# A change to a kernel

A Trainium2 kernel in raw Bass. Each change is traced through the code before it is run; then its result is given, and at the end why.

## The inputs

From the reference program:

~~~python
D_MODEL = 1024
BATCH = 1
SEQ = 256
DEPTH = 2
GRID_W = 64
CTX_LEN = 256
N_EVEN = (DEPTH + 1) // 2
N_ODD = DEPTH // 2
HEAD_DIM = 64
ATTN_HEADS = (D_MODEL // 2) // HEAD_DIM
ATTN_KV_HEADS = ATTN_HEADS // 4
ATTN_GROUP = ATTN_HEADS // ATTN_KV_HEADS
WINDOW = 128
ATTN_BLOCK = 128
ROPE_BASE = 10000.0
HGRN_EXPAND = 128
HGRN_WIDTH = D_MODEL // 2
HGRN_HEADS = HGRN_WIDTH // HGRN_EXPAND
HGRN_DK = HGRN_EXPAND
HGRN_DV = HGRN_EXPAND
CHUNK = 64
RET_HEADS = 4
RET_DK = D_MODEL // RET_HEADS
RET_DV = 2 * RET_DK
RET_BASE = 10000.0
FFN_HIDDEN = -(-8 * D_MODEL // (3 * 256)) * 256
A_Q = ATTN_HEADS * HEAD_DIM
A_KV = ATTN_KV_HEADS * HEAD_DIM
EVEN_PARTS = (('a_q', A_Q), ('a_k', A_KV), ('a_v', A_KV), ('b_q', HGRN_WIDTH), ('b_ff', HGRN_WIDTH),
              ('b_fb', HGRN_WIDTH), ('b_i', HGRN_WIDTH), ('b_g', HGRN_WIDTH))
EVEN_IN = A_Q + 2 * A_KV + 5 * HGRN_WIDTH
EVEN_OUT = A_Q + HGRN_HEADS * HGRN_DV
ODD_OUT = RET_HEADS * RET_DV
EPS = 1e-6
DN_HEADS = 8
def setup_inputs(seed=0):
    out = dict(first_inputs(seed))
    for name, value in second_inputs(seed + 1).items():
        if name != "x":
            out[name + "_2"] = value
    return out
def setup_inputs(seed=0):
    import zlib
    import numpy as np
    out = dict(_drawn_inputs(seed))
    spreads = {}
    factors = {'norm_g': 4.031,
     'attn_qk_norm_g': 8.0,
     'attn_sink': 8.0,
     'hgrn_out_norm_g': 8.0,
     'hgrn_lb': 8.0,
     'norm_mix_2': 4.818,
     'dn_norm_2': 7.643,
     'swa_q_norm_2': 8.0,
     'swa_k_norm_2': 8.0,
     'swa_sinks_2': 3.885,
     'norm_ffn_2': 3.041,
     'ffn_conv_b_2': 5.245}
    for name, (base, spread) in spreads.items():
        noise = np.random.default_rng([zlib.crc32(name.encode()), seed]).standard_normal(out[name].shape)
        drawn = base * np.exp(spread * noise) if base else spread * noise
        out[name] = jnp.asarray(drawn.astype(out[name].dtype))
    for name, factor in factors.items():
        out[name] = (out[name] * factor).astype(out[name].dtype)
    return out
~~~

## The kernel

This version passes the check below. Parts that the changes do not touch are left out, as marked.

~~~python
from contextlib import ExitStack
import numpy as np
import concourse.bass as bass
from concourse import mybir
F32 = mybir.dt.float32
I32 = mybir.dt.int32
U8 = mybir.dt.uint8
ALU = mybir.AluOpType
ACT = mybir.ActivationFunctionType
AXX = mybir.AxisListType.X
P = 128
D = 1024
KD = D // P
# ... lines 14 to 20 stand in the diff
EVEN_HEADS, HD = 8, 64
# ... lines 22 to 25 left out
RING = 2
# ... lines 27 to 75 left out
F_COLS = {}
# ... lines 77 to 82 left out
class Plan:
# ... lines 84 to 91 stand in the diff
    def add(self, stage, engine):
        self.own[stage].append(self.jobs)
# ... lines 94 to 99 left out
    def free_jobs(self, stage, n, engine="A"):
        self.start(stage)
        for _ in range(n):
            self.add(stage, engine)
    def weights(self, stage, jobs_per_tile, engine="A"):
        self.start(stage)
        for n in jobs_per_tile:
            for j in range(n):
                self.add(stage, engine[j % len(engine)])
            self.tile_used()
# ... lines 110 to 123 stand in the diff
                    self.tile_used()
            if after and p:
# ... lines 126 to 155 stand in the diff
            a.start(name)
            for n in jobs:
                for left in range(n, 0, -1):
                    a.add(name, engine[(n - left) % len(engine)])
# ... lines 160 to 166 stand in the diff
    a.free_jobs("even_qkT", 2 * NT)
# ... lines 168 to 173 left out
    tiles("ffn0", (("ffn0", [4] * 11),), "AAVV")
    a.pairs("down0", 2)
    a.free_jobs("norm2", 1)
    tiles("odd", (("ret_q", [4, 4]), ("ret_k", [4, 4]), ("ret_v", [4] * 4), ("ret_g", [2] * 4)))
    a.free_jobs("ret_oT", KD)
    a.pairs("ret_out", 1)
    a.free_jobs("norm3", 1)
# ... lines 181 to 187 stand in the diff
        a.weights(f"swa_k@{l}", [2])
# ... lines 189 to 207 left out
def need(eng, sem, value):
    if isinstance(value, int) and value <= 0:
        return
    eng.wait_ge(sem, value)
# ... lines 212 to 216 left out
        self.eng, self.sem, self.n = eng, sem, 0
    def link(self, ins):
        self.n += 1
        ins.then_inc(self.sem, 1)
        self.eng.wait_ge(self.sem, self.n)
class Cursor:
    def __init__(self):
        self.n = 0
    def next(self):
        self.n += 1
        return self.n - 1
def first_then_second_block(nc, a, out):
    pl = make_plan()
    DEPTH2 = a["w_in_2"].shape[0]
    with ExitStack() as ctx:
        def sb(name, shape, dt=F32):
            return ctx.enter_context(nc.sbuf_tensor(name, shape, dt))
        def sem(name):
            return ctx.enter_context(nc.semaphore(name))
        x = sb("x", [P, 2, KD, 256])
# ... lines 237 to 259 stand in the diff
            assert at + n <= ARENA, (at, shape)
            v = arena[:, at:at + n]
            if len(shape) == 1:
                return v
            names = "abcd"[:len(shape)]
            return v.rearrange(f"p ({' '.join(names)}) -> p {' '.join(names)}", **dict(zip(names, shape)))
        def const(name):
            lo, hi = F_COLS[name]
            return fconst[:, lo:hi]
        ident, ones, tri = const("ident"), const("ones"), const("tri")
        def over(v, shape):
            return v.to_broadcast(shape)
# ... lines 272 to 280 stand in the diff
        x_tok = cat
        A0 = 14336
        qk_raw, v_raw = view(A0, 4, 640), view(A0 + 2560, 4, 128)
# ... lines 284 to 290 stand in the diff
        h_kk = [view(A0 + 4096 + 512 * d, 512) for d in range(2)]
# ... lines 292 to 305 stand in the diff
        sqT, skT = view(13312, 8, 256), view(15360, 256)
# ... lines 307 to 311 left out
        dL, dT, dTT, dQ, dY = ([view(B0 + 1024 * j + 512 * c, 4, 128) for c in range(2)] for j in range(5))
# ... lines 313 to 320 stand in the diff
        dab = st[:, 328:360].rearrange("p (t n) -> p t n", t=2)
        pos_i = sb("pos_i", [P, 2], I32)
        ident_in, masks_in = sem("ident_in"), sem("masks_in")
# ... lines 324 to 330 stand in the diff
        acc_full, acc_a, acc_v = sem("acc_full"), sem("acc_emptied_by_scalar"), sem("acc_emptied_by_vector")
        vcol_ps, vcol_sb, cond_e, cond_ready = sem("vcol_ps"), sem("vcol_sb"), sem("cond_e"), sem("cond_ready")
        dve_chain, act_chain = sem("dve_chain"), sem("act_chain")
        setup_done = sem("setup_done")
        ang_ready, rope_ready = sem("ang_ready"), sem("rope_ready")
# ... lines 336 to 341 left out
        lb_x, lb_e = sem("lb_x"), sem("lb_e")
# ... lines 343 to 359 left out
        def wcols(w, lo, hi):
            return w.rearrange("(k p) n -> p k n", p=P)[:, :, lo:hi]
# ... lines 362 to 383 stand in the diff
                    sp.wait_ge(acc_full if kind == "job" else w_part, n)
                width = at = sum(q.shape[2] for q in parts)
                for p in reversed(parts):
                    k, n = p.shape[1], p.shape[2]
# ... lines 388 to 398 stand in the diff
                load(wcols(ew, lo, hi))
# ... lines 400 to 432 left out
            for l in range(DEPTH2):
# ... lines 434 to 444 left out
                up(a["w_up_2"][l])
# ... lines 446 to 452 stand in the diff
                             obuf[:, :, 256 * p:256 * p + 256]).then_inc(out_stored, 16)
# ... lines 454 to 461 stand in the diff
            def weights(width, k=KD):
                t = tile.next()
                slot = t % RING
                pe.wait_ge(w_in[slot], 32 * (t // RING + 1))
                return ring[:, slot, 0:k * width].rearrange("p (k n) -> p k n", k=k)
# ... lines 467 to 471 left out
            def bank():
                n = job.next()
                if n >= 4:
                    emptied(n - 3, pl.who[n - 4])
                return acc[:, n % 4, :]
            def done(stage, n):
                emptied(pl.own[name_of(stage)][n - 1] + 1, pl.who[pl.own[name_of(stage)][n - 1]])
            def stage(name):
                assert (job.n, tile.n) == (pl.job[name_of(name)], pl.tile[name_of(name)]), name
# ... lines 481 to 517 left out
            def down(src, groups, width, ready, after=lambda p: None):
                for p in range(4):
                    banks = [bank() for _ in range(PAIR)]
                    at = 0
                    for g, n in enumerate(groups):
                        w = weights(256, n)
                        for f, b in enumerate(banks):
# ... lines 525 to 529 left out
                            if g == len(groups) - 1:
                                ins.then_inc(acc_full, 1)
                        if g < len(groups) - 1:
                            ins.then_inc(w_part, 1)
                        at += n
                    after(p)
            def transposed(src, tiles, blocks=1, first=0, last=KD):
                for k in range(first * blocks, last * blocks, blocks):
                    b = bank()
                    for q in range(blocks):
                        for j, i in enumerate(tiles):
# ... lines 541 to 583 stand in the diff
                pe.wait_ge(norm_add, 6 * use + 6)
                nc.tensor.matmul(b[:, 0:width], ones, n_sum[:, 0:width], start=True, stop=False)
                pe.wait_ge(norm_sq, KD * use + KD)
                nc.tensor.matmul(b[:, 0:width], ones, n_sq[1][:, 0:width], start=False, stop=True).then_inc(acc_full, 1)
                fresh[0] = use
# ... lines 589 to 612 left out
# ... lines 613 to 622 stand in the diff
            for _ in range(3):
# ... lines 624 to 629 stand in the diff
                b = bank()
                for j in range(4):
                    ins = nc.tensor.transpose(b[:, P * j:P * (j + 1)], qk_p[i][:, P * j:P * (j + 1)], ident)
                ins.then_inc(acc_full, 1)
                b = bank()
                nc.tensor.transpose(b[:, 0:P], qk_p[i][:, 512:640], ident).then_inc(acc_full, 1)
# ... lines 636 to 712 left out
            def param(l):
                assert job.n == pl.job[f"param@{l}"]
                pe.wait_ge(lrow_in, l * 80 + 80)
                for j, n in enumerate((112, 88)):
                    b = bank()
                    nc.tensor.transpose(b[:, 0:n], prow[0:n, j, :], ident[0:n, 0:n]).then_inc(acc_full, 1)
# ... lines 719 to 723 left out
            for lo in (256, 256, 0, 0):
# ... lines 725 to 730 stand in the diff
# ... lines 731 to 913 left out
# ... lines 914 to 934 stand in the diff
                act.dma_start(erow[:, lo:lo + n], src.to_broadcast([P, n])).then_inc(even_in, 16)
            act.dma_start(pos_i[:, :], a["positions_2"][0].rearrange("(t p) -> p t", p=P),
                          allow_slow_non_contiguous=True).then_inc(pos_in, 16)
            def evac(dst, width, func=ACT.Copy, rows_=P, shape=None, first=0, signal=True, **kw):
                if first == 0:
                    job.now = pl.following("A", job.n)
                    job.n = job.now + 1
                    act.wait_ge(acc_full, job.now + 1)
# ... lines 943 to 950 left out
            def stage(name):
# ... lines 952 to 972 stand in the diff
# ... lines 973 to 993 left out
            def shifted(use, width):
                for k in range(KD):
                    act.wait_ge(norm_h, KD * use + k + 1)
                    at = 24 * (use % 2) + k
                    m = mb[:, use // 2 % 2]
                    if width == 512:
                        nc.scalar.activation(hT[:, k, 0:256], hT[:, k, 0:256], ACT.Identity, bias=m[:, 1, at:at + 1])
                    nc.scalar.activation(hT[:, k, 256:512], hT[:, k, 256:512], ACT.Identity,
                                         bias=m[:, 0, at:at + 1]).then_inc(h_ready, 1)
            def norm(use, width, name, after):
                squares(use, both if width == 512 else latent, lambda f: emptied_by_vector(after, f + 1))
                stage(name)
                inverse_rms(width)
                shifted(use, width)
            def attention(base, n, blocks, sink, S, PT, fill):
                for u in range(n + 2):
# ... lines 1010 to 1016 left out
                    if u >= 2:
# ... lines 1018 to 1020 left out
                        nc.scalar.activation(PT[u % 2][:, 0:w], mx[:, 2, 0:w], ACT.Copy).then_inc(att_pt, 1)
# ... lines 1022 to 1037 stand in the diff
            stage("xT")
# ... lines 1039 to 1052 stand in the diff
                mod_after("even")
# ... lines 1054 to 1059 left out
            exp_ln()
# ... lines 1061 to 1066 stand in the diff
            for d in range(2):
# ... lines 1068 to 1070 left out
            for i in BOTH:
                evac(hv[:, i, :], 512)
                mod_after("even")
# ... lines 1074 to 1079 stand in the diff
                evac(ekT[:, P * i:P * (i + 1)], P)
# ... lines 1081 to 1141 left out
            def table(h):
                act.dma_start(r_D[:, h % 2], a["const_ret"][h]).then_inc(dtab_in[h % 2], 16)
# ... lines 1144 to 1156 left out
            for c in range(4):
# ... lines 1158 to 1163 stand in the diff
# ... lines 1164 to 1184 left out
            for l in range(DEPTH2):
# ... lines 1186 to 1300 left out
                for b in range(KF):
# ... lines 1302 to 1304 left out
                    nc.scalar.activation(g_buf[:, b % 2, 0:256], c_buf[:, b % 2, :], ACT.Silu).then_inc(ff_silu, 1)
# ... lines 1306 to 1312 left out
        def _(dve):
# ... lines 1314 to 1321 stand in the diff
            def job_done(name, n):
                dve.wait_ge(acc_a, pl.emptied("A", pl.own[name_of(name)][n - 1] + 1))
            def filled(name, n):
                job = pl.own[name_of(name)][n - 1]
                dve.wait_ge(acc_full, job + 1)
                return acc[:, job % 4, :]
            def rep(v, axis, shape):
                return v.unsqueeze(axis).to_broadcast(shape)
# ... lines 1330 to 1354 stand in the diff
                                            ALU.add, ALU.mult))
            def add_square(use, f, width):
                dve.wait_ge(norm_sq, KD * use + f + 1)
                if f > 1:
                    dve.wait_ge(norm_add, 6 * use + f - 1)
                V.tensor_tensor(n_sum[:, 0:width], n_sum[:, 0:width], n_sq[f % 2][:, 0:width], ALU.add).then_inc(norm_add, 1)
            def scaled_x(use, width):
                dve.wait_ge(norm_rs, use + 1)
                for k in range(KD):
                    if width == 512:
                        V.scalar_tensor_tensor(hT[:, k, 0:256], x[:, 0, k, :], ab[:, use, 1, k:k + 1], n_rs[:, 0:256],
                                               ALU.mult, ALU.mult)
                    V.scalar_tensor_tensor(hT[:, k, 256:512], x[:, 1, k, :], ab[:, use, 0, k:k + 1],
                                           n_rs[:, width - 256:width], ALU.mult, ALU.mult).then_inc(norm_h, 1)
# ... lines 1369 to 1401 left out
            def rotate(dst1, dst2, v1, v2, t1, t2, both, cos, sin):
                V.tensor_tensor(t1[0], both, cos, ALU.mult)
                link(V.tensor_tensor(t2[0], both, sin, ALU.mult))
# ... lines 1405 to 1413 stand in the diff
            for bits in (8, 12):
                step = 2.0 ** (2 - bits - 6 * (bits == 12))
# ... lines 1416 to 1421 left out
            dve.wait_ge(ident_in, 16)
            dve.wait_ge(const_in, 16)
# ... lines 1424 to 1430 left out
            link(V.tensor_scalar(a_cos, a_sin, float(np.pi / 2), None, ALU.add))
# ... lines 1432 to 1458 stand in the diff
                link(V.tensor_tensor(qk_t1, qk_raw[:, i, :], qk_raw[:, i, :], ALU.mult))
# ... lines 1460 to 1466 left out
            for i in BOTH:
# ... lines 1468 to 1492 left out
                    V.tensor_tensor(qp[:, v, :, 32:64], c4[:, hs, 1, :], s4[:, hs, 0, :], ALU.add)
# ... lines 1494 to 1501 stand in the diff
                      lambda u: erow[:, 256 + u % 8:257 + u % 8], eS,
# ... lines 1503 to 1514 left out
            def forget_gates(h):
                for d in range(2):
                    f = hf[d][:, h, :]
                    job_done("even_bf", HG * d + h + 1)
                    V.tensor_scalar(f, f, f_a[:, h:h + 1], f_b[:, h:h + 1], ALU.mult, ALU.add).then_inc(hg_f, 1)
# ... lines 1520 to 1584 left out
            for h in range(HG):
# ... lines 1586 to 1591 left out
                for d in range(2):
# ... lines 1593 to 1596 left out
                    if h and d == 0:
# ... lines 1598 to 1612 stand in the diff
# ... lines 1613 to 1620 left out
                    for j in range(2):
# ... lines 1622 to 1624 left out
                        else:
                            job_done(name, 4 * t + j + 1)
# ... lines 1627 to 1633 stand in the diff
            residual("down0", (1, 0), 2, 512)
# ... lines 1635 to 1642 stand in the diff
                    V.tensor_tensor(rt_c, v, cos, ALU.mult)
# ... lines 1644 to 1651 left out
            for h in range(RET):
# ... lines 1653 to 1655 left out
                for s2 in range(2):
                    dve.wait_ge(ret_s, 2 * h + s2 + 1)
                    V.tensor_tensor(r_P[:, h % 2, 2 * s2:2 * s2 + 2, :], mx[:, s2, :].rearrange("p (s t) -> p s t", s=2),
                                    r_D[:, h % 2, 2 * s2:2 * s2 + 2, :], ALU.mult).then_inc(ret_p, 1)
                for t in range(2):
# ... lines 1661 to 1663 left out
                    V.scalar_tensor_tensor(g, mx[:, 2 + t, :], st[:, 408 + n:409 + n], g,
# ... lines 1665 to 1671 stand in the diff
# ... lines 1672 to 1853 left out
~~~

## The check

Each version is built for the chip and then run in the instruction-level simulator with its race detector on. The run must end, and the outputs must be finite and agree with the reference within bounds. A version can fail by a data race, a semaphore race, a deadlock, NaN or inf, wrong values, a read of memory that it has not written, or a refusal by the build. The simulator fills memory that was never written with NaN and refuses most reads of bytes that still belong to an earlier tile.

## Change 1, to the kernel above

~~~diff
--- before.py
+++ after.py
@@ -14,7 +14,6 @@
 NT = 4
 CTX, LAT, BOTH = (0, 1), (2, 3), (0, 1, 2, 3)
 EPS = 1e-6
-MOD_CHUNKS = 12
 FF = 2816
 KF = FF // P
 FF_SPLIT = (11, 11)
@@ -84,8 +83,8 @@
     def __init__(self):
         self.jobs, self.tiles, self.parts = 0, 0, 0
         self.job, self.tile, self.own = {}, {}, {}
-        self.chunks = {}
-        self.done = []
+        self.slab_jobs = []
+        self.done, self.done_job = [], []
         self.who = ""
     def start(self, stage):
         self.job[stage], self.tile[stage], self.own[stage] = self.jobs, self.tiles, []
@@ -110,14 +109,22 @@
     def tile_used(self):
         self.tiles += 1
         self.done.append(("job", self.jobs))
+        self.done_job.append(self.jobs)
+    def part_used(self):
+        self.tiles += 1
+        self.parts += 1
+        self.done.append(("part", self.parts))
+        self.done_job.append(self.jobs)
+    def slab_tiles(self, stage, n):
+        self.start(stage)
+        for _ in range(n):
+            self.part_used()
     def pairs(self, stage, groups, after=None):
         self.start(stage)
         for p in range(4):
             for g in range(groups):
                 if g < groups - 1:
-                    self.tiles += 1
-                    self.parts += 1
-                    self.done.append(("part", self.parts))
+                    self.part_used()
                 else:
                     self.add(stage, "V")
                     self.add(stage, "V")
@@ -126,30 +133,14 @@
                 self.free_jobs(f"{after}{p - 1}", 1)
         if after:
             self.free_jobs(f"{after}3", 1)
-MOD_START = [("A", 0), ("X", 0), ("A", 1), ("B", 0), ("A", 2), ("N", 0), ("B", 1), ("A", 3), ("B", 2), ("B", 3)]
-MOD_FIRST, MOD_LAST = 4, 4 * MOD_CHUNKS
-MOD_AFTER_JOB = {"even": (11, 18, 20, 22, 24, 26, 28, 30), "ffn0": tuple(range(1, 44, 2)),
-                 "odd": tuple(range(8, 36, 2))}
-def mod_conds(n):
-    return 2 if n < 2 * MOD_CHUNKS else 1
-def mod_steps(n):
-    return sum(KD * mod_conds(c) for c in range(MOD_FIRST, n))
+MOD_GROUPS = [(layer, g) for layer in range(4) for g in range(3)]
+MOD_AFTER_JOB = {"even": tuple(range(12, 28)), "ffn0": tuple(range(44)), "odd": tuple(range(8, 36))}
 def make_plan():
     a = Plan()
-    for kind, n in MOD_START:
-        if kind == "A":
-            a.weights(f"modA{n}", [1])
-        elif kind == "B":
-            a.free_jobs(f"modB{n}", 1)
-        elif kind == "X":
-            a.free_jobs("xT", KD)
-        else:
-            a.free_jobs("norm0", 1)
-    chunk = iter(range(MOD_FIRST, MOD_LAST))
-    def mod(tile):
-        n = next(chunk)
-        a.chunks.setdefault(tile, []).append(n)
-        a.free_jobs(f"mod{n}", 1)
+    a.slab_tiles("modA", 2)
+    a.free_jobs("xT", KD)
+    a.free_jobs("norm0", 1)
+    a.slab_tiles("modA2", 2)
     def tiles(where, stages, engine="A"):
         job = 0
         for name, jobs in stages:
@@ -160,7 +151,7 @@
                     if left == 1:
                         a.tile_used()
                     if job in MOD_AFTER_JOB.get(where, ()):
-                        mod(a.tiles - (left == 1))
+                        a.slab_jobs.append(a.jobs)
                     job += 1
     tiles("even", (("even_q", [4]), ("even_k", [4]), ("even_v", [4]), ("even_bq", [HG]), ("even_bf", [HG, HG]),
                    ("even_bi", [4]), ("even_bg", [4])))
@@ -181,7 +172,7 @@
     a.weights("ffn1", [4] * 11, "AAVV")
     a.free_jobs("param@0", 2)
     a.pairs("down1", 2)
-    assert next(chunk, None) is None
+    assert len(a.slab_jobs) == KD * (len(MOD_GROUPS) - 1)
     for l in range(2):
         a.free_jobs(f"norm@{l}", 1)
         a.weights(f"swa_q@{l}", [2, 2])
@@ -237,23 +228,20 @@
         hT = sb("hT", [P, KD, NT * P])
         ring = sb("ring", [P, RING, WT])
         gate = sb("gate", [P, 2, D])
-        ybuf = sb("ybuf", [P, 2, 512])
         fconst = sb("fconst", [P, F_WIDTH])
         bconst = sb("bconst", [P, 2048], U8)
         vcols = sb("vcols", [P, 256])
         modc = sb("modc", [P, 4, 2, 48])
         mb = sb("mb", [P, 2, 2, 48])
         ab = sb("ab", [P, 8, 2, KD])
-        mod_w = sb("mod_w", [P, 2, 2, 512])
-        shared = sb("shared", [P, 1024])
-        mod_acc = shared[:, :].rearrange("p (c n) -> p c n", c=2)
-        brow, pcols = shared[:, 520:808], shared[:, 808:1024]
-        cond = sb("cond", [P, 2, KD, 2])
+        mod_w = sb("mod_w", [P, 2, 2048])
+        mod_rows = sb("mod_rows", [P, 512])
+        brow, pcols = sb("brow", [P, 288]), sb("pcols", [P, 216])
+        cond = sb("cond", [P, KD, 32])
         st = sb("st", [P, 512])
         erow = sb("erow", [P, 264])
-        dg = sb("dg", [P, 2, 512])
         eps = sb("eps", [P, 1])
-        ARENA = 24320
+        ARENA = 24064
         arena = sb("arena", [P, ARENA])
         def view(at, *shape):
             n = int(np.prod(shape))
@@ -272,9 +260,10 @@
         acc = ctx.enter_context(nc.psum_tensor("acc", [P, 4, 512], F32))
         mx = ctx.enter_context(nc.psum_tensor("mx", [P, 4, 512], F32))
         n_sum, n_sq, n_rs = gate[:, 0, 0:512], [gate[:, 0, 512:1024], gate[:, 1, 0:512]], gate[:, 1, 512:1024]
-        obuf = gate[:, :, :]
+        obuf, ybuf = gate[:, :, :], gate[:, 0, :].rearrange("p (n t) -> p n t", n=2)
+        dg = mod_w[:, 1, 0:1024].rearrange("p (d n) -> p d n", d=2)
         hv, hg_, hq = view(0, 4, 512), view(2048, 4, 512), view(4096, 4, 512)
-        rows = view(2048, 2, 512)[0:2]
+        vrows = view(2048, 2, P)
         masks = view(0, 2048)
         hf = [view(6144, 4, 512), view(8192, 4, 512)]
         cat = view(10240, 4, 1024)
@@ -284,7 +273,7 @@
         qk_t0, qk_t1 = view(A0 + 3072, 640), view(A0 + 3712, 640)
         qk_p = [view(A0 + 4352, 640), view(A0 + 4992, 640), gate[:, 0, 0:640], gate[:, 1, 0:640]]
         ekT, eqT = view(A0 + 5632, 512), view(A0 + 6144, 4, 512)
-        eS = [view(A0 + 8192, 512), view(A0 + 8704, 512), mod_w[:, 0, 0, :]]
+        eS = [view(A0 + 8192, 512), view(A0 + 8704, 512), mod_w[:, 0, 0:512]]
         ePT = [view(A0 + 9216, 512), gate[:, 1, 512:1024]]
         e_set = [[view(A0 + 2048 * d + 512 * j, 512) for j in range(4)] for d in range(2)]
         e_q = [[e_set[d][2] for d in range(2)], [gate[:, d, 0:512] for d in range(2)]]
@@ -292,14 +281,14 @@
         h_kd = view(A0 + 5632, 2, 4, 128)
         h_sc = [view(A0 + 6656 + 512 * d, 4, 128) for d in range(2)]
         h_S = [view(A0 + 7680 + 1024 * d, 8, 128) for d in range(2)]
-        h_cum = [view(A0 + 5120, 512), mod_acc[:, 0, :]]
-        h_kz = [gate[:, 1, 512:1024], mod_acc[:, 1, :]]
+        h_cum = [view(A0 + 5120, 512), mod_w[:, 0, 512:1024]]
+        h_kz = [gate[:, 1, 512:1024], mod_w[:, 0, 1024:1536]]
         o_sq = gate[:, 0, 512:1024]
         ffT4, ffT2 = view(0, KF, 512), view(0, KF, 256)
         g_buf, c_buf = view(16384, 2, 512), view(18944, 2, 256)
         rv, rg, rk, rq = view(0, 4, 2048), view(8192, 2, 2048), view(12288, 8, 512), view(16384, 8, 256)
         r_t = view(18432, 2, 2, 256)
-        r_P, r_D, r_junk = view(19456, 2, 4, 256), view(21504, 2, 4, 256), view(23552, 512)
+        r_P, r_D, r_junk = view(19456, 2, 4, 256), view(21504, 2, 4, 256), gate[:, 0, 0:512]
         dnf = view(0, 24, 256)
         sqk, s_v = view(6144, 2, 1152), view(8448, 2, 128)
         s_t0, s_t1, s_p = view(8704, 1152), view(9856, 1152), view(11008, 2, 1152)
@@ -313,8 +302,8 @@
         t_in, t_st = view(B0 + 5120, 4, 128), view(B0 + 5632, 4, 128)
         t_g, kdec, kbe = view(B0 + 6144, 4, 128), view(B0 + 6656, 4, 128), view(B0 + 7168, 4, 128)
         dS, nwT, qdec, o_t = (view(B0 + 7680 + 512 * j, 4, 128) for j in range(4))
-        vb = [view(17920, 4, 128), view(22784, 4, 128)]
-        vn = [view(23296 + 512 * c, 4, 128) for c in range(2)]
+        vb = [view(17920, 4, 128), gate[:, 1, 0:512].rearrange("p (h t) -> p h t", h=4)]
+        vn = [view(22784 + 512 * c, 4, 128) for c in range(2)]
         l2_sq, l2_rs = view(B0, 2, 512), view(B0 + 1024, 2, 512)
         srope = sb("srope", [P, 2, 16])
         prow = sb("prow", [P, 2, P])
@@ -324,7 +313,8 @@
         const_in, rows_in, x_in, even_in = sem("const_in"), sem("rows_in"), sem("x_in"), sem("even_in")
         lrow_in, lbc_in, pos_in = sem("layer_rows_in"), sem("layer_bcast_in"), sem("positions_in")
         dtab_in = [sem("dtab0_in"), sem("dtab1_in")]
-        mod_in, mod_sum = [sem("mod0_in"), sem("mod1_in")], sem("mod_sum")
+        mod_in = [sem("mod0_in"), sem("mod1_in")]
+        mod_used, mod_sb, mod_t, mod_c = sem("mod_slabs_used"), sem("mod_rows_sb"), sem("mod_cols_ps"), sem("mod_cols_sb")
         out_stored = sem("out_stored")
         w_in = [sem(f"weights{s}_in") for s in range(RING)]
         w_part = sem("weights_partly_used")
@@ -362,22 +352,27 @@
         block = ctx.enter_context(nc.Block())
         @block.sync
         def _(sp):
-            tile, piece = Cursor(), Cursor()
-            PIECES = KD // 2
-            def load_chunk(n):
-                layer, c = n // MOD_CHUNKS, n % MOD_CHUNKS
-                w = a["mod_w"][layer] if layer < 2 else a["w_ada_2"][layer - 2]
-                for g in range(PIECES):
-                    i = piece.next()
+            tile, slab = Cursor(), Cursor()
+            first_tile = {0: pl.tile["even_k"], 1: pl.tile["even_k"], KD * 2: pl.tile["ffn0"] + 2,
+                          KD * 2 + 1: pl.tile["ffn0"] + 2}
+            def load_slabs(t):
+                while slab.n < len(pl.slab_jobs):
+                    i = slab.n
+                    if i in first_tile and t < first_tile[i]:
+                        return
+                    if i >= 2 and pl.slab_jobs[i - 2] > pl.done_job[t - RING]:
+                        return
                     if i >= 2:
-                        m, read = MOD_FIRST + (i - 2) // PIECES, (i - 2) % PIECES + 1
-                        sp.wait_ge(mod_sum, mod_steps(m) + 2 * mod_conds(m) * read)
-                    sp.dma_start(mod_w[:, i % 2], wcols(w, 512 * c, 512 * c + 512)[:, 2 * g:2 * g + 2, :]).then_inc(
+                        sp.wait_ge(mod_used, i - 1)
+                    layer, g = MOD_GROUPS[1 + i // KD]
+                    w = a["mod_w"][layer] if layer < 2 else a["w_ada_2"][layer - 2]
+                    k = i % KD
+                    sp.dma_start(mod_w[:, i % 2, :], w[P * k:P * (k + 1), 2048 * g:2048 * g + 2048]).then_inc(
                         mod_in[i % 2], 16)
+                    slab.next()
             def load(*parts):
                 t = tile.next()
-                for n in pl.chunks.get(t - 1, ())[:1]:
-                    load_chunk(n)
+                load_slabs(t)
                 slot = t % RING
                 if t >= RING:
                     kind, n = pl.done[t - RING]
@@ -388,11 +383,8 @@
                     at -= n
                     dst = ring[:, slot, 0:k * width].rearrange("p (k n) -> p k n", k=k)[:, :, at:at + n]
                     sp.dma_start(dst, p).then_inc(w_in[slot], 16 if len(parts) == 2 else 32)
-                for n in pl.chunks.get(t - 1, ())[1:]:
-                    load_chunk(n)
-            sp.wait_ge(rows_in, 16 * 7)
-            for c in range(MOD_FIRST):
-                load(wcols(a["mod_w"][0], 512 * c, 512 * c + 512))
+            for t in range(4):
+                load(wcols(a["mod_w"][0], 0, 2048)[:, 2 * t:2 * t + 2, :])
             ew = a["even_w_in"][0]
             for lo, hi in ((0, 512), (512, 640), (640, 768), (768, 1280), (1280, 1792), (1792, 2304),
                            (2304, 2816), (2816, 3328)):
@@ -446,7 +438,7 @@
                 if l + 1 < DEPTH2:
                     layer_rows(l + 1)
                 down(a["w_down_2"][l], FF_SPLIT)
-            assert tile.n == pl.tiles
+            assert tile.n == pl.tiles and slab.n == len(pl.slab_jobs)
             for p in range(4):
                 sp.wait_ge(acc_a, pl.emptied("A", pl.own[f"out{p}"][0] + 1))
                 sp.dma_start(out[0].rearrange("(t p) d -> p t d", p=P)[:, :, 256 * p:256 * p + 256],
@@ -454,8 +446,8 @@
             sp.wait_ge(out_stored, 64)
         @block.tensor
         def _(pe):
-            job, tile, chunk, own, filling = Cursor(), Cursor(), Cursor(), Cursor(), Cursor()
-            chunk.n = MOD_FIRST
+            job, tile, slab, own, filling = Cursor(), Cursor(), Cursor(), Cursor(), Cursor()
+            turned = [0]
             layer, fresh = [None], [None]
             def name_of(stage):
                 return stage if layer[0] is None else f"{stage}@{layer[0]}"
@@ -541,43 +533,36 @@
                             at = P * (q * len(tiles) + j)
                             ins = nc.tensor.transpose(b[:, at:at + P], src[:, i, P * (k + q):P * (k + q + 1)], ident)
                     ins.then_inc(acc_full, 1)
-            def mod_start():
-                for kind, n in MOD_START:
-                    if kind == "X":
-                        stage("xT")
-                        pe.wait_ge(x_in, 32)
-                        transposed(x_tok, BOTH)
-                        continue
-                    if kind == "N":
-                        norm(0, 512, "norm0")
-                        continue
-                    stage(f"mod{kind}{n}")
-                    if kind == "A":
-                        w = weights(512)
-                        b = bank()
-                        for k in range(KD):
-                            ins = nc.tensor.matmul(b[0:2, :], cond[:, n // 24, k, :], w[:, k, :],
-                                                   start=k == 0, stop=k == KD - 1)
-                    else:
-                        b = bank()
-                        done(f"modA{n}", 1)
-                        for q in range(4):
-                            ins = nc.tensor.matmul(b[:, 2 * q:2 * q + 2], rows[:, n % 2, P * q:P * (q + 1)],
-                                                   ident[0:2, 0:2], start=True, stop=True)
-                    ins.then_inc(acc_full, 1)
-            def mod():
-                n = chunk.next()
-                assert job.n == pl.job[f"mod{n}"]
-                b = bank()
-                pe.wait_ge(mod_sum, mod_steps(n + 1))
-                for c in range(mod_conds(n)):
-                    for q in range(4):
-                        ins = nc.tensor.matmul(b[:, 4 * c + q:4 * c + q + 1], mod_acc[:, c, P * q:P * (q + 1)],
-                                               ones[:, 0:1], start=True, stop=True)
-                ins.then_inc(acc_full, 1)
+            def mod_slab(w, k):
+                for c in range(4):
+                    ins = nc.tensor.matmul(mx[32 * c:32 * c + 32, 3, :], cond[:, k, :], w[:, 512 * c:512 * c + 512],
+                                           start=k == 0, stop=k == KD - 1, tile_position=(0, 32 * c))
+                return ins
+            def mod_tiles(name, first):
+                stage(name)
+                for k in (first, first + 2):
+                    w = weights(2048, 2)
+                    mod_slab(w[:, 0, :], k)
+                    mod_slab(w[:, 1, :], k + 1).then_inc(w_part, 1)
+            def mod_turn():
+                g = turned[0]
+                pe.wait_ge(mod_sb, g + 1)
+                need(pe, mod_c, g)
+                for q in range(4):
+                    ins = nc.tensor.transpose(mx[:, 2, P * q:P * (q + 1)], mod_rows[:, P * q:P * (q + 1)], ident)
+                ins.then_inc(mod_t, 1)
+                turned[0] += 1
+            def mod_flush():
+                if slab.n % KD == 0 and turned[0] < slab.n // KD + 1:
+                    mod_turn()
             def mod_after(where):
                 if where and own.next() in MOD_AFTER_JOB[where]:
-                    mod()
+                    mod_flush()
+                    i = slab.next()
+                    pe.wait_ge(mod_in[i % 2], 16 * (i // 2 + 1))
+                    if MOD_GROUPS[1 + i // KD] == (2, 0) and i % KD == 0:
+                        pe.wait_ge(cond_ready, 2)
+                    mod_slab(mod_w[:, i % 2, :], i % KD).then_inc(mod_used, 1)
             def norm(use, width, name):
                 stage(name)
                 b = bank()
@@ -613,10 +598,16 @@
             pe.wait_ge(ident_in, 16)
             pe.wait_ge(rows_in, 16 * 7)
             for j in range(2):
-                ins = nc.tensor.transpose(mx[:, 0, P * j:P * (j + 1)], dg[:, j, 0:P], ident)
+                ins = nc.tensor.transpose(mx[:, 0, P * j:P * (j + 1)], vrows[:, j, :], ident)
             ins.then_inc(vcol_ps, 1)
             pe.wait_ge(cond_ready, 1)
-            mod_start()
+            mod_tiles("modA", 0)
+            stage("xT")
+            pe.wait_ge(x_in, 32)
+            transposed(x_tok, BOTH)
+            norm(0, 512, "norm0")
+            mod_tiles("modA2", 4)
+            mod_turn()
             stage("even_q")
             for width in (512, P, P):
                 by_token(BOTH, width, where="even")
@@ -624,6 +615,7 @@
                 by_feature(HG, 0, 512, where="even")
             for _ in range(2):
                 by_token(BOTH, 512, where="even")
+            mod_flush()
             stage("even_qkT")
             for i in BOTH:
                 pe.wait_ge(qk_ready, i + 1)
@@ -725,6 +717,8 @@
                 by_feature(4, lo, 512, where="odd")
             for tok in (BOTH,) * 4 + (LAT,) * 4:
                 by_token(tok, 512, where="odd")
+            mod_flush()
+            pe.wait_ge(mod_c, len(MOD_GROUPS))
             done("ret_v", 16)
             for h in range(RET):
                 pe.wait_ge(ret_rope, h + 1)
@@ -914,21 +908,23 @@
             assert job.n == pl.jobs and tile.n == pl.tiles
         @block.scalar
         def _(act):
-            job, chunk, own = Cursor(), Cursor(), Cursor()
-            chunk.n = MOD_FIRST
+            job, slab, own = Cursor(), Cursor(), Cursor()
+            turned = [0]
             chain = Chain(act, act_chain)
             layer = [None]
-            act.dma_start(ident, a["const_f"][:, 0:P]).then_inc(ident_in, 16)
+            act.dma_start(fconst[:, 0:2 * P], a["const_f"][:, 0:2 * P]).then_inc(ident_in, 16)
             for dst, src in (
-                (dg[0:96, 0, 0:P], a["mod_b"].rearrange("l (b p) -> (l b) p", p=P)),
-                (dg[96:128, 0, 0:P], a["norm_g"].rearrange("l h (k p) -> (l h k) p", p=P)),
-                (dg[0:96, 1, 0:P], a["b_ada_2"].rearrange("l (b p) -> (l b) p", p=P)),
-                (dg[96:104, 1, 0:P], a["c"].rearrange("o (k p) -> (o k) p", p=P)),
-                (dg[104:112, 1, 0:P], a["c_ctx"].rearrange("(k p) -> k p", p=P)),
-                (dg[112:120, 1, 0:P], a["c_2"].rearrange("o (k p) -> (o k) p", p=P)),
-                (dg[120:128, 1, 0:P], a["hgrn_lb"].rearrange("l (k p) -> (l k) p", p=P)),
+                (vrows[0:96, 0, :], a["mod_b"].rearrange("l (b p) -> (l b) p", p=P)),
+                (vrows[96:128, 0, :], a["norm_g"].rearrange("l h (k p) -> (l h k) p", p=P)),
+                (vrows[0:96, 1, :], a["b_ada_2"].rearrange("l (b p) -> (l b) p", p=P)),
+                (vrows[96:104, 1, :], a["c"].rearrange("o (k p) -> (o k) p", p=P)),
+                (vrows[104:112, 1, :], a["c_ctx"].rearrange("(k p) -> k p", p=P)),
+                (vrows[112:120, 1, :], a["c_2"].rearrange("o (k p) -> (o k) p", p=P)),
+                (vrows[120:128, 1, :], a["hgrn_lb"].rearrange("l (k p) -> (l k) p", p=P)),
             ):
                 act.dma_start(dst, src).then_inc(rows_in, 16)
+            for j, name in enumerate(("ctx", "x")):
+                act.dma_start(x_tok[:, 2 * j:2 * j + 2, :], a[name][0].rearrange("(t p) d -> p t d", p=P)).then_inc(x_in, 16)
             for lo, src in ((0, a["attn_qk_norm_g"][0, 0:1, :]), (64, a["attn_qk_norm_g"][0, 1:2, :]),
                             (128, a["hgrn_out_norm_g"]), (256, a["attn_sink"])):
                 n = src.shape[1]
@@ -952,21 +948,31 @@
                 assert pl.following("A", job.n) == pl.following("A", pl.job[name_of(name)]), name
             def emptied_by_vector(stage, n):
                 act.wait_ge(acc_v, pl.emptied("V", pl.own[name_of(stage)][n - 1] + 1))
-            def mod_start(kind, n):
-                stage(f"mod{kind}{n}")
-                if kind == "A":
-                    evac(rows[:, n % 2, :], 512, rows_=2)
-                else:
-                    c = 4 * (n % MOD_CHUNKS)
-                    evac(modc[:, n // MOD_CHUNKS, :, c:c + 4], 8, shape=("p (b c) -> p c b", dict(c=2)))
-            def mod():
-                n = chunk.next()
-                stage(f"mod{n}")
-                c, conds = 4 * (n % MOD_CHUNKS), mod_conds(n)
-                evac(modc[:, n // MOD_CHUNKS, 0:conds, c:c + 4], 4 * conds, shape=("p (c b) -> p c b", dict(c=conds)))
+            def mod_rows_out(g):
+                nc.scalar.activation(mod_rows[:, :], mx[:, 3, :], ACT.Copy).then_inc(mod_sb, 1)
+            def mod_turn():
+                g = turned[0]
+                layer, part = MOD_GROUPS[g]
+                act.wait_ge(mod_t, g + 1)
+                cols = mx[:, 2, :].rearrange("p (q c r) -> p c q r", q=4, c=4)
+                for j in range(2 if layer < 2 else 1):
+                    ins = nc.scalar.activation(
+                        modc[:, layer, j, 16 * part:16 * part + 16].rearrange("p (c q) -> p c q", c=4),
+                        cols[:, :, :, j], ACT.Copy)
+                ins.then_inc(mod_c, 1)
+                turned[0] += 1
+            def mod_flush():
+                if slab.n % KD == 0 and turned[0] < slab.n // KD + 1:
+                    mod_turn()
             def mod_after(where):
                 if own.next() in MOD_AFTER_JOB[where]:
-                    mod()
+                    mod_flush()
+                    i = slab.next()
+                    if i % KD == KD - 1:
+                        act.wait_ge(mod_used, i + 1)
+                        mod_rows_out(1 + i // KD)
+                        if MOD_GROUPS[1 + i // KD] == (1, 2):
+                            nc.scalar.activation(cond[:, :, 0], vcols[:, 240:248], ACT.Copy).then_inc(cond_ready, 1)
             def exp_ln():
                 nc.scalar.preload_act_table_set(EXP_LN)
             def silu_tanh():
@@ -1022,16 +1028,9 @@
                     fill(u)
             silu_tanh()
             act.wait_ge(vcol_sb, 1)
-            for blk, j, lo in ((0, 0, 224), (0, 1, 232), (1, 0, 240), (1, 1, 240)):
-                ins = nc.scalar.activation(cond[:, blk, :, j], vcols[:, lo:lo + KD], ACT.Silu)
-            ins.then_inc(cond_ready, 1)
-            mod_start(*MOD_START[0])
-            for j, name in enumerate(("ctx", "x")):
-                act.dma_start(x_tok[:, 2 * j:2 * j + 2, :], a[name][0].rearrange("(t p) d -> p t d", p=P)).then_inc(x_in, 16)
-            act.dma_start(fconst[:, P:], a["const_f"][:, P:]).then_inc(const_in, 16)
-            act.wait_ge(ang_ready, 1)
-            nc.scalar.activation(srope[:, :, :], st[:, 464:496].rearrange("p (t f) -> p t f", t=2),
-                                 ACT.Sin).then_inc(rope_ready, 1)
+            nc.scalar.activation(vcols[:, 240:248], vcols[:, 240:248], ACT.Silu)
+            nc.scalar.activation(cond[:, :, 0], vcols[:, 224:232], ACT.Silu)
+            nc.scalar.activation(cond[:, :, 1], vcols[:, 232:240], ACT.Silu).then_inc(cond_ready, 1)
             exp_ln()
             act.wait_ge(lb_x, 1)
             nc.scalar.activation(st[:, 336:344], st[:, 328:336], ACT.Exp).then_inc(lb_e, 1)
@@ -1039,14 +1038,14 @@
             for f in range(KD):
                 evac(both(f), 512, shape=("p (c t) -> p c t", dict(c=2)))
             squares(0, both, lambda f: act.wait_ge(acc_a, pl.emptied("A", pl.own["xT"][f] + 1)))
-            for job_ in MOD_START[2:5]:
-                mod_start(*job_)
             stage("norm0")
             inverse_rms(512)
-            for job_ in MOD_START[6:]:
-                mod_start(*job_)
+            act.wait_ge(w_part, 4)
+            mod_rows_out(0)
+            mod_turn()
+            shifted(0, 512)
+            act.dma_start(fconst[:, 2 * P:], a["const_f"][:, 2 * P:]).then_inc(const_in, 16)
             act.dma_start(masks, a["const_b"]).then_inc(masks_in, 16)
-            shifted(0, 512)
             silu_tanh()
             for i in BOTH:
                 evac(qk_raw[:, i, 0:512], 512)
@@ -1061,6 +1060,9 @@
             act.wait_ge(qk_ss, 1)
             rsqrt(st[:, 120:160], st[:, 80:120], st[:, 120:160], 1.0 / HD, qk_rs)
             silu_tanh()
+            act.wait_ge(ang_ready, 1)
+            nc.scalar.activation(srope[:, :, :], st[:, 464:496].rearrange("p (t f) -> p t f", t=2),
+                                 ACT.Sin).then_inc(rope_ready, 1)
             for h in range(HG):
                 evac(hq[:, h, :], 512, ACT.Silu)
                 mod_after("even")
@@ -1074,6 +1076,7 @@
             for i in BOTH:
                 evac(hg_[:, i, :], 512, ACT.Silu)
                 mod_after("even")
+            mod_flush()
             exp_ln()
             for i in BOTH:
                 evac(eqT[:, :, P * i:P * (i + 1)], 512, shape=("p (j t) -> p j t", dict(j=4)))
@@ -1158,6 +1161,7 @@
                 for t in range(2):
                     evac(rg[:, t, 512 * c:512 * (c + 1)], 512, ACT.Silu)
                     mod_after("odd")
+            mod_flush()
             exp_ln()
             for h in range(RET):
                 for t in range(2):
@@ -1314,8 +1318,6 @@
             V = nc.vector
             chain = Chain(dve, dve_chain)
             link = chain.link
-            chunk = Cursor()
-            chunk.n = MOD_FIRST
             layer = [None]
             def name_of(stage):
                 return stage if layer[0] is None else f"{stage}@{layer[0]}"
@@ -1330,25 +1332,6 @@
             def mod_cols(layer, first, n, bias):
                 link(V.tensor_tensor(mb[:, layer, :, first:first + n], modc[:, layer, :, first:first + n],
                                      rep(vcols[:, bias + first:bias + first + n], 1, [P, 2, n]), ALU.add))
-            def mod_chunk():
-                n = chunk.next()
-                step, conds = mod_steps(n), mod_conds(n)
-                for k in range(KD):
-                    i = (n - MOD_FIRST) * (KD // 2) + k // 2
-                    w = mod_w[:, i % 2, k % 2, :]
-                    if k % 2 == 0:
-                        dve.wait_ge(mod_in[i % 2], 16 * (i // 2 + 1))
-                    if k == 0 and n > MOD_FIRST:
-                        dve.wait_ge(acc_full, pl.job[f"mod{n - 1}"] + 1)
-                    for c in range(conds):
-                        col = cond[:, n // 24, k, c:c + 1]
-                        if k == 0:
-                            ins = V.tensor_scalar(mod_acc[:, c, :], w, col, None, ALU.mult)
-                        else:
-                            dve.wait_ge(mod_sum, step + 1 - conds)
-                            ins = V.scalar_tensor_tensor(mod_acc[:, c, :], w, col, mod_acc[:, c, :], ALU.mult, ALU.add)
-                        ins.then_inc(mod_sum, 1)
-                        step += 1
             def factor(use, gain):
                 at = 8 + 24 * (use % 2)
                 link(V.scalar_tensor_tensor(ab[:, use], mb[:, use // 2 % 2, :, at:at + KD], 1.0, rep(gain, 1, [P, 2, KD]),
@@ -1405,9 +1388,28 @@
                 V.tensor_tensor(dst1, t1[1], t2[2], ALU.subtract)
                 return V.tensor_tensor(dst2, t1[2], t2[1], ALU.add)
             V.memset(eps[:, :], EPS)
+            V.memset(cond[:, :, :], 0.0)
             dve.wait_ge(vcol_ps, 1)
             V.tensor_copy(vcols[:, :], mx[:, 0, 0:256]).then_inc(vcol_sb, 1)
             dve.wait_ge(vcol_sb, 1)
+            m = st[:, 344:348]
+            link(V.tensor_tensor(m, vcols[:, 248:252], vcols[:, 252:256], ALU.max))
+            V.tensor_tensor(st[:, 328:336].rearrange("p (l h) -> p l h", l=2),
+                            vcols[:, 248:256].rearrange("p (l h) -> p l h", l=2), rep(m, 1, [P, 2, 4]),
+                            ALU.subtract).then_inc(lb_x, 1)
+            dve.wait_ge(lb_e, 1)
+            link(V.tensor_tensor(st[:, 348:352], st[:, 336:340], st[:, 340:344], ALU.add))
+            link(V.reciprocal(st[:, 348:352], st[:, 348:352]))
+            link(V.tensor_tensor(st[:, 348:352], st[:, 336:340], st[:, 348:352], ALU.mult))
+            link(V.tensor_scalar(st[:, 344:348], st[:, 348:352], -0.5, 0.5, ALU.mult, ALU.add))
+            link(V.tensor_tensor(st[:, 348:352], st[:, 348:352], st[:, 344:348], ALU.add))
+            f_a, f_b = st[:, 344:348], st[:, 348:352]
+            for f in range(1, KD - 1):
+                add_square(0, f, 512)
+            dve.wait_ge(mod_c, 1)
+            mod_cols(0, 0, 16, 0)
+            factor(0, vcols[:, 96:104])
+            scaled_x(0, 512)
             TAU = 2.0 * np.pi
             parts = []
             left = TAU
@@ -1432,27 +1434,8 @@
             link(V.tensor_scalar(t3, a_cos, float(np.pi), -TAU, ALU.is_gt, ALU.mult))
             link(V.tensor_tensor(a_cos, a_cos, t3, ALU.add))
             V.tensor_scalar(ang[:, :, :, :], ang[:, :, :, :], 3.1415925, -3.1415925, ALU.min, ALU.max).then_inc(ang_ready, 1)
-            m = st[:, 344:348]
-            link(V.tensor_tensor(m, vcols[:, 248:252], vcols[:, 252:256], ALU.max))
-            V.tensor_tensor(st[:, 328:336].rearrange("p (l h) -> p l h", l=2),
-                            vcols[:, 248:256].rearrange("p (l h) -> p l h", l=2), rep(m, 1, [P, 2, 4]),
-                            ALU.subtract).then_inc(lb_x, 1)
-            dve.wait_ge(lb_e, 1)
-            link(V.tensor_tensor(st[:, 348:352], st[:, 336:340], st[:, 340:344], ALU.add))
-            link(V.reciprocal(st[:, 348:352], st[:, 348:352]))
-            link(V.tensor_tensor(st[:, 348:352], st[:, 336:340], st[:, 348:352], ALU.mult))
-            link(V.tensor_scalar(st[:, 344:348], st[:, 348:352], -0.5, 0.5, ALU.mult, ALU.add))
-            link(V.tensor_tensor(st[:, 348:352], st[:, 348:352], st[:, 344:348], ALU.add))
-            f_a, f_b = st[:, 344:348], st[:, 348:352]
-            for f in range(1, KD - 1):
-                add_square(0, f, 512)
-            job_done("modB3", 1)
-            mod_cols(0, 0, 16, 0)
-            factor(0, vcols[:, 96:104])
-            scaled_x(0, 512)
             dve.wait_ge(masks_in, 16)
             V.tensor_copy(bconst[:, :], masks)
-            mod_chunk()
             dve.wait_ge(even_in, 64)
             for i in BOTH:
                 job_done("even_k", i + 1)
@@ -1494,8 +1477,6 @@
                 V.tensor_tensor(kp[:, :, 0:32], c4[:, 8:10, 0, :], s4[:, 8:10, 1, :], ALU.subtract)
                 V.tensor_tensor(kp[:, :, 32:64], c4[:, 8:10, 1, :], s4[:, 8:10, 0, :], ALU.add).then_inc(qk_ready, 1)
                 dve.wait_ge(qk_ready, i + 1)
-            for _ in MOD_AFTER_JOB["even"][1:]:
-                mod_chunk()
             win = const("win").rearrange("p (t k) -> p t k", t=2)
             attention(0, 32, lambda u: 2 if u < 16 else 4,
                       lambda u: win[:, 0, 0:256] if u < 16 else win[:, (u - 16) // 8, :],
@@ -1598,15 +1579,12 @@
                         normed(h - 1)
             squares(HG - 1)
             normed(HG - 1).then_inc(cat_ready, 1)
-            job_done("mod11", 1)
+            dve.wait_ge(mod_c, 3)
             mod_cols(0, 16, 32, 0)
             factor(1, vcols[:, 104:112])
             residual("even_out", (1, 0), 1, 512)
             def feed_forward(name, n_tok, ffT, conv=None):
                 for t in range(11):
-                    if name == "ffn0":
-                        mod_chunk()
-                        mod_chunk()
                     for j in range(2 if conv is not None else 0):
                         b = 2 * t + j
                         g = filled(name, 4 * t + j + 1)
@@ -1627,7 +1605,7 @@
                         u = filled(name, 4 * t + j + 3)
                         V.tensor_tensor(ffT[:, b, :], g_buf[:, j, 0:n_tok], u[:, 0:n_tok], ALU.mult).then_inc(acc_v, 1)
             feed_forward("ffn0", 512, ffT4)
-            job_done("mod23", 1)
+            dve.wait_ge(mod_c, 6)
             mod_cols(1, 0, 48, 48)
             factor(2, vcols[:, 112:120])
             factor(3, vcols[:, 120:128])
@@ -1635,8 +1613,6 @@
             rr = const("ret_rope")
             cos, sin = rep(rr[:, 0:256], 1, [P, 2, 256]), rep(rr[:, 256:512], 1, [P, 2, 256])
             rt_c, rt_s = r_t[:, 0], r_t[:, 1]
-            for _ in MOD_AFTER_JOB["odd"]:
-                mod_chunk()
             for h in range(RET):
                 for last, v in enumerate((rq[:, 2 * h:2 * h + 2, :], rk[:, 2 * h:2 * h + 2, 256:512])):
                     job_done("ret_k", 2 * h + 2)
@@ -1665,7 +1641,7 @@
                                            ALU.mult, ALU.mult).then_inc(ret_n, 1)
             residual("ret_out", (0,), 3, 256)
             feed_forward("ffn1", 256, ffT2)
-            job_done("mod47", 1)
+            dve.wait_ge(mod_c, 12)
             def layer_params(l):
                 dve.wait_ge(acc_a, pl.emptied("A", pl.own[f"param@{l}"][1] + 1))
                 link(V.tensor_tensor(mb[:, l, 0, :], modc[:, 2 + l, 0, :], vcols[:, 48 * l + 128:48 * l + 176], ALU.add))
~~~

### Trace

1. Hunks in order.
 - Plan: `chunks` becomes `slab_jobs` and `done_job`; adds `part_used`, `slab_tiles`; mod jobs leave the job list.
 - Buffers: `ybuf` becomes a view of `gate[:,0]`, `dg` of `mod_w[:,1,0:1024]`; `mod_w` is [P,2,2048]; `mod_rows`, `brow`, `pcols` and `cond` [P,KD,32] are new or resized; ARENA 24064; `eS[2]`, `h_cum[1]`, `h_kz[1]`, `r_junk`, `vb[1]`, `vn` move.
 - Semaphores: `mod_sum` goes; `mod_used`, `mod_sb`, `mod_t`, `mod_c` come.
 - Sync queue: `load_slabs`, four mod weight tiles.
 - Tensor: `mod_slab` into mx bank 3, `mod_turn` into mx bank 2.
 - Scalar: `mod_rows_out`, `mod_turn`, reordered setup.
 - Vector: `mod_chunk` removed, setup reordered, waits become `mod_c` 1, 3, 6, 12.

2. Space. Floats removed per partition: 1024 (`ybuf`) + 2048 (`mod_w`) + 1024 (`shared`) + 32 (`cond`) + 1024 (`dg`) + 256 (arena) = 5408. Added: 4096 + 512 + 288 + 216 + 256 = 5368. Net is 160 bytes smaller. Visible views: `ePT[0]` ends at 14336+9216+512 = 24064, `h_S[1]` at 24064, `r_D` at 23552, `vn[1]` at 23808. All fit ARENA.

3. Counts. Even has 4+4+4+4+8+4+4 = 32 jobs; 12..27 give 16 slabs. ffn0 gives 44, odd 8..35 gives 28. Sum 88 = 8*11, so the assert holds. Group boundaries: 16 slabs finish groups 1, 2; after ffn0, 60 slabs finish through group 7 with 4 over; odd finishes group 11. `mod_c` 3 after even, 6 during ffn0 and 12 after odd are all reachable.

4. Initial tiles. `load(wcols(...)[:, 2*t:2*t+2, :])` has k=2, n=2048, one part, so `w_in` gains 32. Tensor takes `weights(2048, 2)` with k = 0, 2, then 4, 6, matching tile t to rows 2t, 2t+1. The second slab of each tile increments `w_part`; the plan gives parts 1..4. Sync waits part 1 for tile 2, part 2 for tile 3. Scalar waits `w_part` 4 before `mod_rows_out(0)`. Consistent.

5. Is the matmul legal? Stationary is `cond[:, k, :]`, 128x32; moving is 512 columns of fp32; output is 32 partitions at 32c, one bank, `tile_position=(0, 32 * c)`. The Trainium skill's tensor page requires the column tile to match the output's start partition, and it does. Its PSUM page says zero regions are per bank and quadrant, so four open groups in bank 3 do not clear each other. Different column tiles may share a bank. `cond` columns 2..31 are zeroed by `V.memset(cond[:, :, :], 0.0)`, ahead of the copy that increments `vcol_sb`, which scalar awaits before writing columns 0 and 1. All 128 rows of bank 3 are therefore written and finite.

6. Index map. Row 32c+r, column 128q+p transposes to partition p, column 128q+32c+r. `"p (q c r) -> p c q r"` then lands at `16*part + 4c + q`, which is feature 2048*part+512c+128q. Correct. Layers 2, 3 write only j=0; `layer_params` reads `modc[:, 2 + l, 0, :]`. No unwritten read there.

7. Slab handshake. In even, slab 0 follows job 12. Slab 7 follows job 19; scalar waits `mod_used` 8 and increments `mod_sb` to 2. At job 20 tensor flushes: `mod_sb` >= 2, `mod_c` >= 1, transposes, `mod_t` 2, then slab 8 with start=True. Scalar's flush after job 20 waits `mod_t` 2. Bank 3 is thus overwritten only after scalar has read it, and bank 2 only after `mod_c`. At the start, slab.n=0 with turned=1 gives 1<1, no stray turn. `mod_rows` is rewritten only after `mod_used` of a later slab, behind the transposes in matmul order. No two engines meet in a bank.

8. Can sync deadlock? For a four-job tile T with slabs 0..3, at t=T+2 slab 2 waits `mod_used` 1, slab 3 waits 2, slab 4 waits 3, slab 5 waits 4. Slab 6 stops, since `slab_jobs[4] > done_job[T]`. Each wait concerns a slab whose job lies in T and whose data was already issued, with tile T+1 already loading. Tensor never needs tile T+2 for them. At a group edge tensor also needs scalar's `mod_sb`, which needs only the preceding job. In ffn0 edges fall at jobs 7, 15, 23, 31, 39, each the fourth of a tile; the bank of job 4t+3 is freed by vector from tile t-1. No cycle. The final slabs: 86 and 87 wait on 84 and 85, loaded before the last odd tiles.

9. `mod_in` counting. Slabs i and i-2 share a semaphore, and i is issued only after `mod_used` i-1, that is, after i-2 was read. One DMA is in flight per semaphore. Clean.

10. `cond` rewrite. 1+i//8 = 5 ends at i=39; scalar waits `mod_used` 40, copies `vcols[:, 240:248]`, increments `cond_ready` to 2; slab 40 waits 2. The silu of 240:248 precedes the increment of `cond_ready` to 1, and scalar later waits on tensor work that waited for it, so the reread is ordered.

11. After even's `mod_flush`, tensor has no `mod_c` wait before attention writes mx. Could bank 2 be overwritten while scalar reads? Attention scores need `ekT` and `eqT`, evacuated by scalar after its own `mod_flush`; scalar is a strict FIFO. Closed by that dependency. In odd the explicit `pe.wait_ge(mod_c, len(MOD_GROUPS))` covers it.

12. Aliases on `mod_w`. Slabs 16, 17 are held back to ffn0's third tile. Sync has by then waited for the last `even_out` job through `done[t - RING]`, so the attention and HGRN users of `eS[2]`, `h_cum[1]`, `h_kz[1]` are over. `dg` would collide with slab 61, resident across down0, if the residual used it; its users are in left-out lines. The same holds for `ybuf` over `n_sum` and `n_sq`.

13. Setup order. `ident_in` now covers `fconst[:, 0:2P]`, for `ident` and, by its size, `ones`. Vector reaches `const_in` after `scaled_x`; scalar issues that DMA after `shifted(0, 512)`, which needs `scaled_x` only. `lb_x` then `lb_e` come before the norm on both engines. `ang_ready` is awaited by scalar after `qk_ss`, which vector produces later than `ang_ready`. No cycle. `f_a`, `f_b` in st 344:352 now predate the angle work, whose temporaries are left out.

14. Masks go to view(0,2048); `hv` is written by scalar only after `qk_ss`, behind vector's copy to `bconst`. `vrows` is read by tensor before `vcol_ps`, well before `hg_`.

15. Weighing: no printed line yields a fault. The riskiest access is the reuse of mx banks 2 and 3 across groups, closed by `pe.wait_ge(mod_sb, g + 1)` and `need(pe, mod_c, g)`. Residual risk lies in the hidden users of `ybuf`, `dg` and the angle temporaries. The forecast is a pass.

Verdict before the run: it passes the check (chance of passing: 76 in 100).

### Result

The version passed the check. It also gave the right result on a Trainium2 chip.

## Why change 1 passed

A near version failed with a data race:

~~~text
PsumBankConflict: PSUM bank conflict (core 0): PE WRITE(mx) and the earlier Activation READ(mx) both use PSUM bank 6, partitions 0-31, and nothing orders them: the earlier instruction is Activation instruction #409 and engine PE is only synchronized with Activation instructions through #408.
Prior Instruction I-9369 : ACT Activation wait:S[mod_cols_ps]>=12 out=[dt.float32@modc_set+320:[[384, 128], [1, 16]]] in=[dt.float32@mx_set+1024:[[2048, 128], [32, 4], [128, 4]], 0, 1, 0] func=ActivationFunctionType.Copy  update:S[mod_cols_sb]++1
[cut]
~~~

From that version to this one:

~~~diff
--- before.py
+++ after.py
@@ -719,4 +719,5 @@
                 by_token(tok, 512, where="odd")
             mod_flush()
+            pe.wait_ge(mod_c, len(MOD_GROUPS))
             done("ret_v", 16)
             for h in range(RET):
~~~

The weakest place is the last column turn, after the odd stage. Odd slabs follow jobs 8 to 35, so slab 87's group is turned only by the `mod_flush()` after the loops. Tensor transposes into `mx[:, 2, ...]` and increments `mod_t` to 12. Scalar then copies that bank out and increments `mod_c`.

Tensor's next printed waits are `done("ret_v", 16)` and `ret_rope`. Both rest on jobs evacuated before the `ret_g` stage, so neither covers scalar's final copy. No later turn runs `need(pe, mod_c, g)` either. Only `pe.wait_ge(mod_c, len(MOD_GROUPS))`, that is 12, orders it.

The near version lacks exactly that line. Its message names an Activation read waiting `mod_cols_ps` >= 12, with input offset 1024 (`mx` bank 2). Its output offset 320 is 3*96+32, layer 3, part 2: the twelfth group. Tensor was synchronized only through #408, one short of the read, #409. The tensor write is not identified; it is likely a retention product, since vector reads `mx[:, 2 + t, :]`.

The rule is in the message: two engines on one PSUM bank and the same partitions need an order. The Trainium skill's PSUM page agrees, per bank and quadrant, and describes such a collision as a hardware error. The even flush needs no such line, because attention waits for `eqT`, which scalar evacuates after its own flush.

The trace in hindsight. The forecast was right. Step 11 decided it: it asked whether mx bank 2 could be overwritten while scalar reads, closed the even case by `eqT`, and named the explicit odd wait. Step 15, however, credited `need(pe, mod_c, g)` for the riskiest reuse; that orders one turn against the next, while the near version broke after the last turn, where only the step 11 line helps. Steps 12 and 13 left the users of `dg`, `ybuf` and the angle temporaries open because those lines are left out. The simulator pass with its race detector found no fault there, and the chip run gave the right result, though the chip run does not by itself prove the order.

To carry over. When a change lends a PSUM bank to a side task, check the last use before the main stage takes the bank back: the wait inside the side task orders only its own next turn, so the handover needs a wait or a data dependency on the reader's completion.
